# A change to a kernel

A Trainium2 kernel in raw Bass. Each change is traced through the code before it is run; then its result is given, and at the end why.

## The inputs

From the reference program:

~~~python
D_MODEL = 2048
BATCH = 1
SEQ = 256
DEPTH = 1
HEAD_DIM = 64
MIX_WIDTH = D_MODEL
SWA_WIDTH = 3 * MIX_WIDTH // 8
SWA_HEADS = SWA_WIDTH // HEAD_DIM
SWA_KV_HEADS = SWA_HEADS // 3
SWA_GROUP = SWA_HEADS // SWA_KV_HEADS
WINDOW = 128
SWA_BLOCK = 128
REL_BUCKETS = 32
REL_MAX_DIST = 128
GLA_WIDTH = 3 * MIX_WIDTH // 8
GLA_HEADS = 4
GLA_DV = GLA_WIDTH // GLA_HEADS
GLA_DK = GLA_DV // 2
GLA_LOWRANK = 16
GLA_CHUNK = 64
GATE_NORMALIZER = 16.0
GATE_LOG_MIN = -1.0
SB_WIDTH = MIX_WIDTH - SWA_WIDTH - GLA_WIDTH
SB_HEADS = SB_WIDTH // HEAD_DIM
SB_BLOCK = 128
D_FF = 4 * D_MODEL
RMS_EPS = 1e-6
NEG_INF = -1e30
PROJ_SIZES = (
    SWA_WIDTH, SWA_KV_HEADS * HEAD_DIM, SWA_KV_HEADS * HEAD_DIM,
    GLA_HEADS * GLA_DK, GLA_HEADS * GLA_DK, GLA_WIDTH, GLA_WIDTH, GLA_LOWRANK,
    SB_WIDTH, SB_WIDTH, SB_WIDTH,
)
PROJ_WIDTH = sum(PROJ_SIZES)
HEAD_DIM_2 = 128
N_Q_HEADS = 8
N_KV_HEADS = 2
GQA_GROUP = N_Q_HEADS // N_KV_HEADS
ATTN_WIDTH = N_Q_HEADS * HEAD_DIM_2
def setup_inputs(seed=0):
    out = dict(first_inputs(seed))
    for name, value in second_inputs(seed + 1).items():
        if name != "x":
            out[name + "_2"] = value
    return out
def setup_inputs(seed=0):
    import zlib
    import numpy as np
    out = dict(_drawn_inputs(seed))
    spreads = {}
    factors = {'swa_sinks': 4.109,
     'gla_gate_b': 4.218,
     'gla_norm': 3.739,
     'sb_out_norm': 2.838,
     'rel_bias_table_2': 8.0,
     'b_ada_2': 2.762,
     'pre_norm_g_2': 8.0,
     'post_norm_g_2': 8.0,
     'attn_sink_2': 8.0,
     'pool_scale_2': 8.0,
     'b_merge_2': 39.248,
     'swa_out_norm': 2.961}
    for name, (base, spread) in spreads.items():
        noise = np.random.default_rng([zlib.crc32(name.encode()), seed]).standard_normal(out[name].shape)
        drawn = base * np.exp(spread * noise) if base else spread * noise
        out[name] = __import__('jax').numpy.asarray(drawn.astype(out[name].dtype))
    for name, factor in factors.items():
        out[name] = (out[name] * factor).astype(out[name].dtype)
    return out
~~~

## The kernel

This version passes the check below. Parts that the changes do not touch are left out, as marked.

~~~python
import math
from contextlib import ExitStack
import numpy as np
import concourse.bass as bass
from concourse import mybir
from concourse.alu_op_type import AluOpType as ALU
P = 128
D_MODEL = 2048
TOK = 256
NT = TOK // P
KC = D_MODEL // P
NW = 512
D_FF = 4 * D_MODEL
EPS = 1e-6
NEG = -1e30
HD = 64
SWA_HEADS, SWA_KV, SWA_GROUP, SWA_W = 12, 4, 3, 768
GLA_HEADS, GLA_DK, GLA_DV, GLA_RANK, GLA_CHUNK = 4, 96, 192, 16, 64
SB_HEADS, SB_W = 8, 512
Q_HEADS2, KV_HEADS2, HD2 = 8, 2, 128
POOL_SIZES = (2, 4, 8, 16)
PGW = 256
PAD = max(POOL_SIZES) // 2
BUCKETS = 32
WINDOW = 128
TAB = 512
BUCKET_ROWS = BUCKETS + 1
RAW, SPLIT, AHEAD = 8, 4, 3
SUB = 2
WARM_UP = (2, 3, 4)
ADA_W = 3 * D_MODEL // 4
GRP = 32
FOLD = slice(32, 32 + GRP)
ADA_ROWS = 3 * D_MODEL // P
V_MIX, V_MLP, V_PRE, V_GAIN, V_C, V_POOL, V_FIN, V_MER, V_COLS = 0, 16, 32, 48, 64, 80, 88, 104, 136
C_ID, C_TRI, C_REV, C_SUFFIX, C_STRICT, C_NEG, C_ONES, C_CHUNK = range(8)
# ... lines 37 to 42 left out
    mats = [a == b, (a <= b) & same, (a > b) & same, a >= b, a < b,
            np.where(a < b, 0.0, NEG), np.ones((P, P)), chunk]
    mats = np.stack([np.asarray(m, np.float32) for m in mats], 1)
    def buckets(n, exact, span):
        f = np.float32
        ratio = np.log(np.maximum(n, 1).astype(f) / f(exact)).astype(f) / f(math.log(WINDOW / exact))
        large = exact + (ratio * f(span - exact)).astype(np.int32)
        return np.where(n < exact, n, np.minimum(large, span - 1))
# ... lines 51 to 54 left out
    both = np.where(-dist > 0, half, 0) + buckets(np.abs(dist), half // 2, half)
    both = np.where(np.abs(dist) <= WINDOW, both, BUCKETS)
# ... lines 57 to 65 left out
SWA_END = SWA_W + 2 * SWA_KV * HD
BLR_AT = SWA_END + 2 * GLA_HEADS * GLA_DK + 2 * GLA_HEADS * GLA_DV
SB_AT = BLR_AT + GLA_RANK
TAIL_AT = SWA_END + 4 * NW
ALL = tuple(range(KC // SUB))
IN_COLS = [(0, NW), (NW, NW), (2 * NW, SWA_END - 2 * NW),
# ... lines 72 to 75 left out
O_BANK = [2, 3, 0, 1]
IN2_TURNED = [2, 4, 4, 4, 4, 4, 4, 4, 4]
def straight_subs():
    def block(w, col, n, pairs, lhs, bank, first=True, last=True, turned=0):
        return [(w, P * SUB * p, col, n, lhs, SUB * p, bank, first and k == 0, last and k == len(pairs) - 1, turned)
                for k, p in enumerate(pairs)]
# ... lines 82 to 98 left out
STRAIGHT = straight_subs()
QUARTERS = 4
ADA_OPS = [0, 2, 4, 6, 7, 9, 11, 13, 14, 16, 18, 20, 21, 23, 25, 27, 28, 30, 32, 34, 35, 37, 39, 41, 42, 44, 46, 48,
           49, 51, 53, 55]
ADA_LOADS = [5 + 7 * _v // 2 for _v in range(16)]
MLP_SUBS, MERGE_SUBS = 8 * len(ALL), 3 * len(ALL)
PHASE = {}
# ... lines 106 to 111 left out
SUBS = _at
OUT_AT = 8 * len(IN_COLS)
HALVED = 28
SWA_PAIRS = [(0, 3), (1, 4), (2, 5), (6, 9), (7, 10), (8, 11), (12, 13), (14, 15)]
SWA_ORDER = [(0, 3, 1, 4, 2, 5), (6, 9, 7, 10, 8, 11), (0, 3, 1, 4, 2, 5, 6, 9, 7, 10, 8, 11)]
SB_ORDER = (0, 2, 1, 3)
STAGES = []
def stage(phase, slot, name, P=0, A=0, D=0, G=0):
    STAGES.append((phase, slot, name, dict(P=P, A=A, D=D, G=G)))
# ... lines 121 to 152 left out
stage("P1", 59, "sb_Q1", D=2)
stage("P1", 60, "in6", A=1)
stage("P1", 62, "sb_S1", P=1, D=2)
stage("P1", 64, "sb_W1", A=1)
stage("P1", 64, "in7", A=1)
stage("P1", 65, "sb_V1", P=1, D=1)
stage("P1", 66, "gla_A", P=1, A=1)
stage("P1", 66, "sb_N", A=2, G=2)
stage("P1", 68, "gla_B", P=1, A=3)
stage("P1", 69, "sb_M", D=1)
stage("P1", 70, "gla_K", D=2)
stage("P1", 71, "in8", A=1)
stage("P1", 72, "gla_C", P=1, A=1)
stage("P1", 74, "gla_D", D=1)
stage("P1", 75, "swa_N", A=2, G=2)
stage("P1", 77, "gla_E", P=1, A=1, D=1)
stage("P1", 78, "swa_M", D=1)
stage("P1", 79, "gla_F", P=1, D=1)
stage("P1", 79, "in9", A=1)
stage("P1", 81, "gla_G01", P=1, D=2)
stage("P1", 83, "gla_G2", P=1, D=1)
stage("P1", 86, "mix_T0", P=4, A=4, D=4)
stage("P1", 87, "in10", A=1)
stage("P1", 88, "mix_T1", P=1, A=1, D=1)
stage("P1", 89, "gla_O", P=1, A=1, G=2)
stage("P1", 90, "gla_R", A=1)
# ... lines 179 to 241 left out
    for phase, (_, _, turns) in PHASE.items():
# ... lines 243 to 254 left out
BASE, TURN, BY_SLOT = counts()
assert [s[:2] for s in STAGES] == sorted([s[:2] for s in STAGES]), "stages in the order of their slots"
def step(e, name, k, turn=None):
    phase, before_, steps = BASE[name]
    assert 0 <= k <= steps[e], (e, name, k)
    n = before_[e] + k
    return n if turn is None else turn * TURN[phase][e] + n
def done(e, name, turn=None):
    return step(e, name, BASE[name][2][e], turn)
def program(nc, t, out):
    f32, f32r = mybir.dt.float32, mybir.dt.float32r
    ACT = mybir.ActivationFunctionType
    AX = mybir.AxisListType
    ctx = ExitStack()
    with ctx:
        def sem(name):
            return ctx.enter_context(nc.semaphore(name))
        KB = 1024
        base = (nc.sbuf_base + 31) // 32 * 32
        room = nc.sbuf_usable_end - base
        ctx.enter_context(nc.sbuf_tensor("fence", [P, room // 4 - 16], f32))
        def put(name, at, shape, dt=f32):
            size = (4 * int(np.prod(shape[1:])) + 31) // 32 * 32
            assert at + size <= room - 64, (name, at, size, room)
            return nc.alloc_sbuf_tensor_at(name, shape, dt, offset=base + at), at + size
        raw, at = put("raw", 0, [P, RAW, SUB, NW])
        w_hi, at = put("w_hi", at, [P, SPLIT, SUB, NW], f32r)
        w_lo, at = put("w_lo", at, [P, SPLIT, SUB, NW], f32r)
        x, at = put("x_res", at, [P, NT, D_MODEL])
        X_AT = at
        x_pair, at = put("X_pair", at, [P, KC, 2, TOK], f32r)
        x_hi, x_lo = x_pair[:, :, 0, :], x_pair[:, :, 1, :]
        mats, at = put("mats", at, [P, 8, P])
        vecs, at = put("vecs_sb", at, [P, V_COLS])
        stat, at = put("stat", at, [P, 96])
        small, at = put("small", at, [P, 96])
        half, at = put("minus_half", at, [P, 8])
        cs, at = put("c_silu", at, [P, KC])
        ada_v, at = put("ada_v", at, [P, 2, KC])
        pre_g, at = put("pre_gain", at, [P, KC])
        sinks, at = put("sinks", at, [P, SWA_HEADS + Q_HEADS2])
        nsinks, at = put("nsinks", at, [P, SWA_HEADS + Q_HEADS2])
        AR = at
        Y_AT = (room - 64 - 32 * KB) // 32 * 32
        y_pair, _ = put("Y_pair", Y_AT, [P, KC, 2, TOK], f32r)
        y_hi, y_lo = y_pair[:, :, 0, :], y_pair[:, :, 1, :]
        swa, at = put("swa", AR, [P, NT, SWA_END])
        sbp, at = put("sbp", at, [P, NT, 3 * SB_W])
        gla, at = put("gla", at, [P, NT, SB_AT - SWA_END])
        M1_AT = at
        bias1, at = put("bias1", M1_AT, [P, SWA_HEADS, TOK])
        HT_AT = at
        heads_T, _ = put("heads_T", HT_AT, [P, 8, TOK])
        at = HT_AT + 16 * KB
        PR_AT = at
        probs, at = put("probs", PR_AT, [P, 1536])
        probs_T, at = put("probs_T", at, [P, 1536])
        soft, at = put("soft", at, [P, 1536])
        assert at <= room - 64, (at, room)
        onehot, _ = put("onehot_sb", PR_AT, [BUCKET_ROWS, 2, TAB])
        rel, _ = put("rel_sb", PR_AT + 4 * KB, [BUCKET_ROWS, SWA_HEADS + Q_HEADS2])
        tab, _ = put("tab_sb", PR_AT + 8 * KB, [SWA_HEADS, 2, TAB])
        GW = GLA_HEADS * GLA_DK
        GV = GLA_HEADS * GLA_DV
        lg, at = put("log_gate", M1_AT, [P, NT, GW])
        e_dec, at = put("e_dec", at, [P, NT, GW])
        e_inv, at = put("e_inv", at, [P, NT, GW])
        e_end, at = put("e_end", at, [P, NT, GW])
        assert at <= HT_AT
        qd_T, at = put("qd_T", HT_AT, [GLA_DK, NT, GLA_HEADS, P])
        ki_T, at = put("ki_T", at, [GLA_DK, NT, GLA_HEADS, P])
        sc_T, at = put("sc_T", at, [P, NT, GLA_HEADS, P])
        blr_T, at = put("blr_T", at, [GLA_RANK + 1, TOK])
        gw, at = put("gw_sb", at, [GLA_RANK + 1, GW])
        dec, at = put("decay", at, [GLA_DK, GLA_HEADS, 2 * NT])
        assert at <= PR_AT
        state, at = put("state", PR_AT, [GLA_DK, 3, GLA_HEADS, GLA_DV])
        k_inv, at = put("k_inv", PR_AT + 9 * KB, [P, NT, GW])
        ada_w, at = put("ada_w", AR, [P, 2, ADA_W])
        hid, at = put("hid", at, [P, NT, NW])
        x_nf, at = put("x_nf", at, [P, NT, NW])
        norm_f, at = put("norm_f", at, [P, D_MODEL])
        acc, at = put("ada_acc", at, [P, ADA_W])
        acc_T, at = put("ada_acc_T", at, [P, ADA_W])
        at = max(at, AR + 48 * KB)
        ada_sum, at = put("ada_sum", at, [P, QUARTERS * ADA_W // GRP])
        gate_T, _ = put("gate_T", at, [KC, P])
        b_ada, at = put("b_ada", at, [ADA_ROWS, P])
        post, at = put("post_gain", at, [KC, P])
        gate_v, at = put("gate_v", at, [P, KC])
        row, at = put("gate_row", at, [P, D_MODEL])
        assert at <= Y_AT, (at, Y_AT)
        y_n, _ = put("y_n", X_AT, [P, NT, D_MODEL])
        tmp_T, _ = put("tmp_T", X_AT + 16 * KB, [P, 4, NW])
# ... lines 349 to 352 left out
        w_grp, _ = put("w_grp", X_AT + 16 * KB, [P, 4, 2, PGW])
        assert at2 <= X_AT + 32 * KB
        ya, at = put("ya", AR, [P, Q_HEADS2, TOK])
        v2, at = put("v2", at, [P, NT, KV_HEADS2 * P])
        probs2_T, at = put("probs2_T", AR + 12 * KB, [P, 4, 2, P])
        ga, at = put("ga", at, [P, 8, TOK])
        yp, _ = put("yp", at, [P, 8, TOK])
        u, at = put("u", at, [P, 8, PAD + TOK + PAD])
        gp, at = put("gp", at, [P, 8, TOK])
        sums, at = put("window_sums", at, [P, 2, 2, PAD + TOK + PAD])
        assert at <= AR + 48 * KB
        pool_edge, _ = put("pool_edge", AR + 10 * KB, [P, 4, 2, PAD])
        sig, at = put("sig", AR, [P, 2, 4, TOK])
        br, _ = put("br", at, [P, 4, TOK])
        m_hi, at = put("M_hi", AR + 16 * KB, [P, KC, TOK], f32r)
        m_lo, at = put("M_lo", at, [P, KC, TOK], f32r)
        o_sb, _ = put("o_sb", AR, [P, NT, D_MODEL])
        sq, _ = put("sq", X_AT, [P, NT, NW])
        G = ctx.enter_context(nc.psum_tensor("G", [P, 2, NT, NW], f32))
        S = ctx.enter_context(nc.psum_tensor("S", [P, 4, NW], f32))
        gate_row = nc.dram_tensor("gate_scratch", (KC, P), f32, kind="Internal").ap()
        scratch = nc.dram_tensor("bias_scratch", (SWA_HEADS + Q_HEADS2, TAB), f32, kind="Internal").ap()
        ident = mats[:, C_ID, :]
        OPER = {"X": (x_hi, x_lo), "Y": (y_hi, y_lo), "M": (m_hi, m_lo)}
        PAIR = {"X": x_pair, "Y": y_pair}
        def token_bank(bank, tt):
            return G[:, bank, tt, :] if bank < 2 else S[:, 2 * (bank - 2) + tt, :]
        def turn_bank(name, k):
            return G[:, 1, k, :] if name == "res_T3" else S[:, k % 4, :]
        S_BANKS = [S[:, k, :] for k in range(4)]
        G_BANKS = [G[:, k // 2, k % 2, :] for k in range(4)]
# ... lines 384 to 387 left out
        pe_side, act_side, dve_side, pool_side = (sem(n) for n in ("pe_side", "act_side", "dve_side", "pool_side"))
        SIDE = dict(P=pe_side, A=act_side, D=dve_side, G=pool_side)
# ... lines 390 to 400 left out
        def enter(eng, name, turn=None):
            phase, before_, _ = BASE[name]
            for e in "PADG":
                if before_[e]:
                    n = before_[e]
                    eng.wait_ge(SIDE[e], n if turn is None else turn * TURN[phase][e] + n)
        def walk(eng, main, stages, ahead, first, unrolled=()):
            for phase, (at0, n, turns) in PHASE.items():
# ... lines 409 to 431 left out
        def count(s, loop, k=0):
            return s + k if loop is None else loop[0] * loop[1] + s + k
        def swa_head(h):
            p, up = next((p, h == pair[1]) for p, pair in enumerate(SWA_PAIRS) if h in pair)
            return heads_T[HD * up:HD * (up + 1), p, :]
        def moved_heads(b, to, from_):
            low, high = (to[:, 6 * HD * k:6 * HD * (k + 1)].rearrange("p (n u d) -> p u n d", u=2, d=HD) for k in range(2))
            heads = from_.rearrange("p (h d) -> p h d", d=HD)
            if b == 0:
                return [(low, heads[:, 0:6, :].rearrange("p (u n) d -> p u n d", u=2)), (high[:, 0, 0:2, :], heads[:, 6:8, :])]
            return [(high[:, 0, 2, :], heads[:, 0, :]), (high[:, 1, :, :], heads[:, 1:4, :]),
                    (to[:, SWA_W:SWA_W + SWA_KV * HD], from_[:, NW - SWA_KV * HD:])]
        def x_chunks(name):
            k = int(name[-1])
            return list(range(4 * k, 4 * k + 4))
        def mix_chunks(name):
            return {"0": [0, 1, 2, 3, 4, 5, 12, 13], "1": [14, 15], "2": list(range(6, 12))}[name[-1]]
        def last_chunks(name):
            k = int(name[-1])
            return list(range(8)) if k == 0 else [2 * k + 6, 2 * k + 7]
        def chunked(tile):
            return tile[:, :, :].rearrange("p a (c q) -> p (a c) q", q=TOK)
        right = x_nf[:, :, :].rearrange("p a (c q) -> p (a c) q", q=TOK)
        def halves_of(four, k):
            banks = S[:, :, :] if four is S else G[:, :, :, :].rearrange("p a b q -> p (a b) q")
            return banks[:, :, TOK * k:TOK * (k + 1)]
        block = ctx.enter_context(nc.Block())
        def width(s):
            a0, n0, _ = PHASE["P1"]
            return STRAIGHT["P1"][s][3] if s < a0 + n0 else NW
        @block.sync
        def _(sp):
            def load(s, loop, w, row0, col, n):
                if s >= RAW:
                    sp.wait_ge(lo_ready, count(s, loop, 1 - RAW))
                k = s % RAW
                sp.dma_start(raw[:, k, :, 0:n], w[row0:row0 + P * SUB, col].rearrange("(c p) n -> p c n", p=P)
                             ).then_inc(raw_in[k], 16)
            def load_dyn(s, loop, w, row0, col):
                sp.wait_ge(lo_ready, count(s, loop, 1 - RAW))
                k = s % RAW
                sp.dma_start(raw[:, k, :, :], w[row0, col].rearrange("(c p) n -> p c n", p=P)
                             ).then_inc(raw_in[k], 16)
            def load_x(k):
                sp.dma_start(x[:, :, NW * k:NW * (k + 1)], t["x"][:, NW * k:NW * (k + 1)]
                             .rearrange("(t p) n -> p t n", p=P)).then_inc(x_in[k], 16)
            def straight(phase):
                at0 = PHASE[phase][0]
                for s, (w, row0, col, n, *_r) in enumerate(STRAIGHT[phase]):
                    if phase == "P1" and s in (1, 3, 5):
                        load_x((s + 1) // 2)
                    load(at0 + s, None, t[w], row0, slice(col, col + n), n)
            sp.dma_start(mats[:, C_ID, :], t["mats"][:, C_ID, :]).then_inc(ident_in, 16)
            load_x(0)
            sp.dma_start(vecs[:, :], t["vecs"]).then_inc(vecs_in, 16)
# ... lines 487 to 520 left out
        def _(pe):
            def swap(out_, in_):
                return nc.tensor.transpose(out_, in_, ident)
# ... lines 524 to 555 left out
            def gemm_pair(s, loop, slot, lhs, c0, banks, first, last):
                pe.wait_ge(lo_ready, count(s, loop, 1))
                both = PAIR[lhs]
                for c in range(SUB):
                    for j, bank in enumerate(banks):
                        cut = slice(P * j, P * (j + 1))
                        nc.tensor.matmul(bank, w_hi[:, s % SPLIT, c, cut],
                                         both[:, c0 + c, :, :].rearrange("p a q -> p (a q)"),
                                         start=first and c == 0, stop=False, skip_group_check=True)
                        ins = nc.tensor.matmul(bank[:, 0:TOK], w_lo[:, s % SPLIT, c, cut], both[:, c0 + c, 0, :],
                                               start=False, stop=last and c == SUB - 1, skip_group_check=True)
                ins.then_inc(used, 1)
            def warm_up(n):
                for _ in range(n):
                    nc.tensor.matmul(S[:, 3, :], soft[:, 0:P], soft[:, 0:NW], start=True, stop=True)
            waits = {}
            def need(phase, s, e, value):
                waits.setdefault((phase, s), []).append((SIDE[e], value))
# ... lines 574 to 661 left out
            def fold(out_, c0, n):
                nc.tensor.matmul(out_, b_ada[:, :], mats[0:ADA_ROWS, C_ID, c0:c0 + n], start=True, stop=False,
                                 skip_group_check=True)
                sums = ada_sum[:, 4 * c0:4 * (c0 + n)].rearrange("p (c q) -> p q c", q=P // GRP)
                for q in range(P // GRP):
                    ins = nc.tensor.matmul(out_[GRP * q:GRP * (q + 1), :], mats[:, C_CHUNK, FOLD], sums[:, q, :],
                                           start=False, stop=True, skip_group_check=True)
                ins.then_inc(pe_side, 1)
            def cols(tile, at=0):
                return lambda c: (lambda tt: tile[:, tt, P * (c - at):P * (c - at + 1)])
            def stages(name, i):
# ... lines 673 to 688 left out
                if name.startswith("h2_T"):
                    return turn_chunks(name, cols(y_n), last_chunks(name))
                if name == "mod":
                    pe.wait_ge(b_ada_in, 16)
                    pe.wait_ge(const_in, 48)
                    pe.wait_ge(dve_side, step("D", "down2", 2, QUARTERS - 1))
                    fold(G[:, 0, 0, 0:2 * KC], 0, 2 * KC)
                    for _ in range(WARM_UP[2]):
                        nc.tensor.matmul(G[:, 0, 1, :], mats[:, C_ONES, :], norm_f[:, 0:NW], start=True, stop=True)
                    return
                if name == "sb_T0":
                    pe.wait_ge(dve_side, step("D", "swa_L2", 1))
                else:
                    enter(pe, name, i)
                if name == "bias_tab":
                    pe.wait_ge(table_in, 48)
                    nc.tensor.matmul(S[0:SWA_HEADS, 0, :], rel[:, 0:SWA_HEADS], onehot[:, 0, :], start=True, stop=True)
                    nc.tensor.matmul(S[0:Q_HEADS2, 1, :], rel[:, SWA_HEADS:], onehot[:, 1, :],
                                     start=True, stop=True).then_inc(pe_side, 1)
                elif name == "swa_T":
                    for p in range(len(SWA_PAIRS)):
                        for tt in range(NT):
                            ins = swap(S[:, p // 2, TOK * (p % 2) + P * tt:TOK * (p % 2) + P * (tt + 1)],
                                       swa[:, tt, P * p:P * (p + 1)])
                    ins.then_inc(pe_side, 1)
# ... lines 714 to 786 left out
                    at_ = BLR_AT - SWA_END
                    for tt in range(NT):
                        ins = swap(S[0:GLA_RANK, 0, P * tt:P * (tt + 1)], gla[:, tt, at_:at_ + GLA_RANK])
                    ins.then_inc(pe_side, 1)
                elif name == "gla_B":
                    pe.wait_ge(gate_w_in, 32)
                    for tt in range(NT):
                        ins = nc.tensor.matmul(S[:, 1 + tt, 0:GW], blr_T[:, P * tt:P * (tt + 1)], gw[:, :],
                                               start=True, stop=True)
                    ins.then_inc(pe_side, 1)
                elif name == "gla_C":
                    for tt in range(NT):
                        nc.tensor.matmul(S[:, tt, 0:GW], mats[:, C_TRI, :], lg[:, tt, :], start=True, stop=True)
                        nc.tensor.matmul(S[:, 2 + tt, 0:GW], mats[:, C_REV, :], lg[:, tt, :], start=True, stop=True)
                    for h in range(GLA_HEADS):
                        for tt in range(NT):
                            c_ = GW + 4 * h + 2 * tt
                            ins = nc.tensor.matmul(S[0:GLA_DK, 0, c_:c_ + 2], lg[:, tt, GLA_DK * h:GLA_DK * (h + 1)],
                                                   mats[:, C_CHUNK, 0:2], start=True, stop=True)
                    ins.then_inc(pe_side, 1)
                elif name == "gla_E":
                    for tt in range(NT):
                        for h in range(GLA_HEADS):
                            swap(S[0:GLA_DK, tt, P * h:P * (h + 1)], gla[:, tt, GLA_DK * h:GLA_DK * (h + 1)])
                            ins = swap(S[0:GLA_DK, 2 + tt, P * h:P * (h + 1)], k_inv[:, tt, GLA_DK * h:GLA_DK * (h + 1)])
                    ins.then_inc(pe_side, 1)
# ... lines 813 to 880 left out
        def _(act):
            def main(s, loop, slot, *_r):
                k = s % RAW
                n = width(s)
                v = 16 * (s // RAW + 1)
                act.wait_ge(raw_in[k], v if loop is None else loop[0] * (16 * loop[1] // RAW) + v)
                if s >= SPLIT:
                    act.wait_ge(used, count(s, loop, 1 - SPLIT))
                nc.scalar.activation(w_hi[:, s % SPLIT, :, 0:n], raw[:, k, :, 0:n], ACT.Copy).then_inc(hi_ready, 1)
            def halves(name, dst, chunks, i=None, gain=None):
                enter(act, name, i)
                if name == "x_T0":
                    act.wait_ge(vecs_in, 16)
                for k in range(len(chunks) // 2):
                    act.wait_ge(pe_side, step("P", name, k + 1, i))
                    c = chunks[2 * k]
                    if name in ("mix_T0", "mix_T1"):
                        act.wait_ge(used, OUT_AT - len(ALL) + c // SUB + 1)
                    src = turn_bank(name, k).rearrange("p (c q) -> p c q", c=2)
                    if gain is None:
                        nc.scalar.activation(dst[:, c:c + 2, :], src, ACT.Copy).then_inc(act_side, 1)
                    else:
                        for d in range(2):
                            ins = nc.scalar.activation(dst[:, c + d, :], src[:, d, :], ACT.Copy,
                                                       scale=vecs[:, gain + c + d:gain + c + d + 1])
                        ins.then_inc(act_side, 1)
            def mean_square(name, tile, n, col):
                flat = S[:, :, :].rearrange("p a b -> p (a b)")
                for tt in range(NT):
                    if tt:
                        act.wait_ge(act_side, step("A", name, tt))
                    nc.scalar.activation(flat[:, 0:n], tile(tt), ACT.Square, scale=n ** -0.5,
                                         accum_out=stat[:, col + tt:col + tt + 1]).then_inc(act_side, 1)
            def stages(name, i):
                if not BASE[name][2]["A"]:
                    return
                if name.startswith("x_T"):
                    return halves(name, x_hi, x_chunks(name), gain=V_MIX)
                if name.startswith("mix_T"):
                    return halves(name, x_hi, mix_chunks(name), gain=V_GAIN)
# ... lines 921 to 941 left out
                elif name == "bias_tab":
                    act.wait_ge(pe_side, done("P", name))
                    nc.scalar.activation(tab[:, 0, :], S[0:SWA_HEADS, 0, :], ACT.Copy)
                    nc.scalar.activation(tab[0:Q_HEADS2, 1, :], S[0:Q_HEADS2, 1, :], ACT.Copy).then_inc(act_side, 1)
                elif name[:3] == "inb":
                    b = int(name[3:])
# ... lines 948 to 962 left out
                elif name[:2] == "in":
                    b = int(name[2:])
                    act.wait_ge(used, 8 * (b + 1))
                    act.wait_ge(pool_side, done("G", "x_stat"))
                    col, n = IN_COLS[b]
                    dst, a = (swa, 0) if col < SWA_END else (sbp, SB_AT) if col >= SB_AT else (gla, SWA_END)
# ... lines 969 to 973 left out
                elif name == "swa_T":
                    act.wait_ge(pe_side, done("P", name))
                    nc.scalar.activation(heads_T[:, 0:4, :], S[:, 0:2, :].rearrange("p a (h q) -> p (a h) q", h=2),
                                         ACT.Copy).then_inc(act_side, 1)
                elif name in ("sb_T0", "sb_T1"):
                    act.wait_ge(pe_side, done("P", name))
                    p = 4 * int(name[-1])
                    nc.scalar.activation(heads_T[:, p:p + 2, :], S[:, 0, :].rearrange("p (h q) -> p h q", h=2),
                                         ACT.Copy).then_inc(act_side, 1)
                elif name[:5] == "swa_E":
                    g = int(name[-1])
# ... lines 985 to 992 left out
                elif name[:5] == "swa_S":
                    act.wait_ge(pe_side, done("P", name))
                    nc.scalar.activation(probs_T[:, 0:1024], S[:, 0:2, :].rearrange("p a b -> p (a b)"),
                                         ACT.Copy).then_inc(act_side, 1)
                elif name == "swa_N":
                    mean_square(name, lambda tt: swa[:, tt, 0:SWA_W], SWA_W, 4)
                elif name == "sb_N":
                    mean_square(name, lambda tt: sbp[:, tt, 0:SB_W], SB_W, 8)
                elif name[:4] == "sb_Z":
                    act.wait_ge(pe_side, done("P", name))
                    for dst, f in ((probs, ACT.Copy), (probs_T, ACT.Abs)):
                        nc.scalar.activation(dst[:, 0:2 * NW], S[:, 0:2, :].rearrange("p a b -> p (a b)"), f, scale=HD ** -0.5)
                        nc.scalar.activation(dst[:, 2 * NW:3 * NW].rearrange("p (a b) -> p a b", a=2), S[:, 2:4, 0:TOK], f,
                                             scale=HD ** -0.5).then_inc(act_side, 1)
                elif name[:4] == "sb_P":
                    nc.scalar.activation(probs_T[:, :], probs_T[:, :], ACT.Exp, scale=-1.0).then_inc(act_side, 1)
                    act.wait_ge(act_side, step("A", name, 1))
                    nc.scalar.activation(soft[:, :], probs_T[:, :], ACT.Ln, bias=1.0).then_inc(act_side, 1)
                elif name[:4] == "sb_W":
                    nc.scalar.activation(probs_T[:, :], probs[:, :], ACT.Exp).then_inc(act_side, 1)
                elif name == "gla_A":
                    act.wait_ge(pe_side, done("P", name))
                    nc.scalar.activation(blr_T[0:GLA_RANK, :], S[0:GLA_RANK, 0, 0:TOK], ACT.Copy).then_inc(act_side, 1)
                elif name == "gla_B":
                    act.wait_ge(pe_side, done("P", name))
                    nc.scalar.activation(e_dec[:, :, :], S[:, 1:3, 0:GW], ACT.Abs).then_inc(act_side, 1)
                    act.wait_ge(act_side, step("A", name, 1))
                    nc.scalar.activation(e_inv[:, :, :], e_dec[:, :, :], ACT.Exp, scale=-1.0).then_inc(act_side, 1)
                    act.wait_ge(act_side, step("A", name, 2))
                    nc.scalar.activation(e_end[:, :, :], e_inv[:, :, :], ACT.Ln, bias=1.0).then_inc(act_side, 1)
                elif name == "gla_C":
# ... lines 1024 to 1029 left out
                elif name == "gla_E":
                    act.wait_ge(pe_side, done("P", name))
                    nc.scalar.activation(qd_T[:, :, :, :], S[0:GLA_DK, 0:2, :].rearrange("p t (h q) -> p t h q", h=4),
                                         ACT.Copy).then_inc(act_side, 1)
                elif name == "gla_O":
                    act.wait_ge(pe_side, done("P", name))
# ... lines 1036 to 1049 left out
                elif name[:2] == "up":
                    b = int(name[2:])
                    act.wait_ge(used, count(PHASE["P2"][0], (i, MLP_SUBS), 8 * (b + 1)))
                    nc.scalar.activation(right[:, :, :], halves_of((S, G)[b % 2], 1), ACT.Copy).then_inc(act_side, 1)
                elif name[:3] == "hid":
                    b = int(name[3:])
                    act.wait_ge(dve_side, done("D", f"up{b}", i))
                    nc.scalar.activation(x_hi[:, 4 * b:4 * b + 4, :], chunked(hid), ACT.Copy).then_inc(act_side, 1)
                elif name[:4] == "down":
                    n = int(name[4:])
# ... lines 1060 to 1078 left out
                elif name[:5] == "win_S":
                    act.wait_ge(pe_side, done("P", name))
                    nc.scalar.activation(probs2_T[:, 0:2, :, :], S[:, 0, :].rearrange("p (h k q) -> p h k q", h=2, k=2),
                                         ACT.Copy).then_inc(act_side, 1)
                elif name == "pool_W":
                    act.wait_ge(pe_side, done("P", name))
                    nc.scalar.activation(yp[:, 0:4, :], S[:, 0:2, :].rearrange("p a (c q) -> p (a c) q", q=TOK),
                                         ACT.Copy).then_inc(act_side, 1)
                elif name[:2] in ("ya", "yp"):
                    n, c = int(name[-1]), 8 * (name[1] == "p")
                    act.wait_ge(dve_side, step("D", name, 1))
                    nc.scalar.activation(x_hi[:, c + 4 * n:c + 4 * n + 4, :], (yp if c else ya)[:, 4 * n:4 * n + 4, :],
                                         ACT.Copy).then_inc(act_side, 1)
                elif name in ("gate_a", "gate_p"):
                    k = 0 if name == "gate_a" else 1
# ... lines 1094 to 1106 left out
                elif name == "fin_1":
                    act.wait_ge(pool_side, done("G", "o3_1"))
                    nc.scalar.activation(o_sb[:, 1, 0:NW], o_sb[:, 1, 0:NW], ACT.Copy, scale=stat[:, 59:60]).then_inc(act_side, 1)
                elif name[0] == "o":
                    n = int(name[1:])
# ... lines 1112 to 1125 left out
        def _(dve):
            def main(s, loop, slot, phase=None, i=None, local=None):
                k, n = s % RAW, width(s)
                dve.wait_ge(hi_ready, count(s, loop, 1))
                nc.vector.tensor_tensor(w_lo[:, s % SPLIT, :, 0:n], raw[:, k, :, 0:n], w_hi[:, s % SPLIT, :, 0:n],
                                        ALU.subtract).then_inc(lo_ready, 1)
                if phase == "P2" and local in ADA_OPS:
                    v, hf = ADA_OPS.index(local) // 2, ADA_OPS.index(local) % 2
# ... lines 1134 to 1142 left out
            def halves(name, hi, lo, chunks, i=None, gain=None):
# ... lines 1144 to 1146 left out
                for k in range(len(chunks) // 2):
# ... lines 1148 to 1150 left out
                    if gain is None:
                        nc.vector.tensor_tensor(lo[:, c:c + 2, :], src, hi[:, c:c + 2, :],
                                                ALU.subtract).then_inc(dve_side, 1)
                    else:
                        for d in range(2):
# ... lines 1156 to 1159 left out
            def add_halves(dst, four):
                banks = four[:, :, :].rearrange("p b (h q) -> p b q h", h=2) if four is S else \
                    four[:, :, :, :].rearrange("p a b (h q) -> p (a b) q h", h=2)
                return nc.vector.tensor_reduce(dst, banks, axis=AX.X, op=ALU.add)
            def wide(ap, n):
                return ap.unsqueeze(2).broadcast_to([ap.shape[0], ap.shape[1], n])
            def softmax_max(name, parts, dst, nh, sink0, scale):
                for src, to, bias in parts:
                    ins = nc.vector.scalar_tensor_tensor(to, src, scale, bias, ALU.mult, ALU.add)
                ins.then_inc(dve_side, 1)
                dve.wait_ge(dve_side, step("D", name, 1))
                nc.vector.tensor_reduce(small[:, 0:nh], dst, axis=AX.X, op=ALU.max).then_inc(dve_side, 1)
                dve.wait_ge(dve_side, step("D", name, 2))
                nc.vector.scalar_tensor_tensor(small[:, 12:12 + nh], small[:, 0:nh], -1.0, nsinks[:, sink0:sink0 + nh],
                                               ALU.mult, ALU.min).then_inc(dve_side, 1)
                dve.wait_ge(dve_side, step("D", name, 3))
                nc.vector.tensor_tensor(small[:, 24:24 + nh], sinks[:, sink0:sink0 + nh], small[:, 12:12 + nh],
                                        ALU.add).then_inc(dve_side, 1)
            def softmax_sum(name, nh):
                first_step = 1 if name[:5] == "win_M" else 2
                nc.vector.tensor_tensor(small[:, 60:60 + nh], small[:, 36:36 + nh], small[:, 48:48 + nh],
                                        ALU.add).then_inc(dve_side, 1)
                dve.wait_ge(dve_side, step("D", name, first_step))
                nc.vector.reciprocal(small[:, 72:72 + nh], small[:, 60:60 + nh]).then_inc(dve_side, 1)
            def stages(name, i):
# ... lines 1185 to 1207 left out
                if name.startswith("h2_T"):
                    at_ = 4 if name == "h2_T0" else 0
                    enter(dve, name)
                    for k in range(len(last_chunks(name)) // 2):
# ... lines 1212 to 1216 left out
                        nc.vector.tensor_tensor(y_lo[:, c:c + 2, :], whole, y_hi[:, c:c + 2, :],
                                                ALU.subtract).then_inc(dve_side, 1)
                if name[:3] == "h2_":
                    return
# ... lines 1221 to 1267 left out
                elif name[:4] == "sb_Q":
                    nc.vector.scalar_tensor_tensor(soft[:, :], probs[:, :], 0.0, soft[:, :], ALU.max, ALU.add).then_inc(dve_side, 1)
                    dve.wait_ge(dve_side, step("D", name, 1))
                    strict = mats[:, C_STRICT, :].unsqueeze(1).broadcast_to([P, 4, P])
                    a = soft[:, 0:1024].rearrange("p (h q) -> p h q", h=4)[:, :, 0:P]
                    b = soft[:, 1024:1536].rearrange("p (h q) -> p h q", h=4)
                    nc.vector.tensor_tensor(a, a, strict, ALU.mult)
                    nc.vector.tensor_tensor(b, b, strict, ALU.mult).then_inc(dve_side, 1)
                elif name[:4] == "sb_S":
                    dve.wait_ge(pe_side, done("P", name))
                    nc.vector.tensor_tensor(probs[:, :], probs[:, :], S[:, 0:3, :].rearrange("p a b -> p (a b)"),
                                            ALU.subtract).then_inc(dve_side, 1)
                    dve.wait_ge(dve_side, step("D", name, 1))
                    neg = mats[:, C_NEG, :].unsqueeze(1).broadcast_to([P, 4, P])
                    a = probs[:, 0:1024].rearrange("p (h q) -> p h q", h=4)[:, :, 0:P]
                    b = probs[:, 1024:1536].rearrange("p (h q) -> p h q", h=4)
                    nc.vector.tensor_tensor(a, a, neg, ALU.add)
                    nc.vector.tensor_tensor(b, b, neg, ALU.add).then_inc(dve_side, 1)
                elif name[:4] == "sb_V":
                    dve.wait_ge(pe_side, done("P", name))
                    c = 4 * HD * int(name[-1])
                    nc.vector.tensor_copy(sbp[:, :, c:c + 4 * HD], S[:, 3, :].rearrange("p (t n) -> p t n", t=2)).then_inc(dve_side, 1)
                elif name == "gla_K":
                    nc.vector.scalar_tensor_tensor(lg[:, :, :], S[:, 1:3, 0:GW], 0.0, e_end[:, :, :], ALU.min, ALU.subtract
                                                   ).then_inc(dve_side, 1)
                    dve.wait_ge(dve_side, step("D", name, 1))
                    nc.vector.tensor_scalar(lg[:, :, :], lg[:, :, :], 1.0 / 16.0, -1.0, ALU.mult, ALU.max).then_inc(dve_side, 1)
                elif name == "gla_D":
                    q_, k_ = gla[:, :, 0:GW], gla[:, :, GW:2 * GW]
                    nc.vector.scalar_tensor_tensor(q_, q_, GLA_DK ** -0.5, e_dec[:, :, :], ALU.mult, ALU.mult)
                    nc.vector.tensor_tensor(k_inv[:, :, :], k_, e_inv[:, :, :], ALU.mult)
# ... lines 1299 to 1303 left out
                elif name == "gla_F":
                    dve.wait_ge(pe_side, done("P", name))
                    nc.vector.tensor_tensor(sc_T[:, :, :, :].rearrange("p t h q -> p (t h) q"),
                                            S[:, 0:2, :].rearrange("p t (h q) -> p (t h) q", h=4),
                                            mats[:, C_TRI, :].unsqueeze(1).broadcast_to([P, 8, P]), ALU.mult).then_inc(dve_side, 1)
                elif name[:5] == "gla_G":
                    n = int(name[-1])
# ... lines 1311 to 1345 left out
                elif name[:3] == "hid":
                    b = int(name[3:])
                    dve.wait_ge(act_side, done("A", name, i))
                    nc.vector.tensor_tensor(x_lo[:, 4 * b:4 * b + 4, :], chunked(hid), x_hi[:, 4 * b:4 * b + 4, :],
                                            ALU.subtract).then_inc(dve_side, 1)
                elif name == "mlp_rms":
                    nc.vector.tensor_reduce(stat[:, 40:42], stat[:, 32:40].rearrange("p (t n) -> p t n", t=2), axis=AX.X,
# ... lines 1353 to 1378 left out
                                            op=ALU.add).then_inc(dve_side, 1)
                    dve.wait_ge(dve_side, step("D", name, 1))
                    nc.vector.tensor_scalar(stat[:, 84:86], stat[:, 80:82], EPS, None, ALU.add).then_inc(dve_side, 1)
                    dve.wait_ge(dve_side, step("D", name, 2))
                    nc.vector.scalar_tensor_tensor(stat[:, 86:88], stat[:, 84:86], EPS, stat[:, 82:84],
                                                   ALU.mult, ALU.add).then_inc(dve_side, 1)
                elif name[:5] == "x_fin":
                    tt = int(name[-1])
                    nc.vector.scalar_tensor_tensor(x[:, tt, :], x[:, tt, :], stat[:, 84 + tt:85 + tt], norm_f[:, :],
                                                   ALU.mult, ALU.mult).then_inc(dve_side, 1)
                elif name == "vectors":
                    dve.wait_ge(const_in, 48)
                    nc.vector.tensor_scalar(nsinks[:, :], sinks[:, :], -1.0, None, ALU.mult)
                    nc.vector.tensor_tensor(pre_g[:, :], vecs[:, V_PRE:V_PRE + KC], vecs[:, V_FIN:V_FIN + KC],
                                            ALU.mult).then_inc(dve_side, 1)
                elif name == "gate_sum":
                    dve.wait_ge(pe_side, done("P", name))
                    nc.vector.tensor_copy(gate_v[:, :], S[:, 0, 0:KC]).then_inc(dve_side, 1)
                elif name == "gate_row":
                    dve.wait_ge(pe_side, done("P", name))
                    dve.wait_ge(post_in, 16)
                    nc.vector.tensor_tensor(gate_T[:, :], S[0:KC, 1, 0:P], post[:, :], ALU.mult).then_inc(dve_side, 1)
                elif name[:5] == "win_L":
                    g = int(name[-1])
                    dve.wait_ge(pe_side, done("P", name))
# ... lines 1404 to 1423 left out
                elif name in ("pool_0", "pool_1", "pool_2", "pool_3"):
# ... lines 1425 to 1441 left out
                    nc.vector.scalar_tensor_tensor(mid, total, 1.0 / POOL_SIZES[g], mid,
                                                   ALU.mult, ALU.subtract).then_inc(dve_side, 1)
                elif name == "pool_W":
                    dve.wait_ge(pe_side, done("P", name))
                    nc.vector.tensor_copy(yp[:, 4:8, :], S[:, 2:4, :].rearrange("p a (c q) -> p (a c) q", q=TOK)).then_inc(dve_side, 1)
                elif name[:2] in ("ya", "yp"):
# ... lines 1448 to 1457 left out
                    nc.vector.tensor_tensor(x_lo[:, c + n:c + n + 4, :], y[:, n:n + 4, :], x_hi[:, c + n:c + n + 4, :],
                                            ALU.subtract).then_inc(dve_side, 1)
                elif name in ("gate_a", "gate_p"):
                    k = 0 if name == "gate_a" else 1
# ... lines 1462 to 1498 left out
                else:
                    raise AssertionError(name)
            nc.vector.memset(soft[:, 0:NW], 0.0).then_inc(zeros_ready, 1)
            walk(dve, main, stages, AHEAD, AHEAD)
        @block.gpsimd
        def _(pool):
            def one_over_rms(name, src, dst, n, k0=0):
                nc.gpsimd.tensor_scalar(stat[:, dst:dst + n], stat[:, src:src + n], EPS, None, ALU.add).then_inc(pool_side, 1)
                pool.wait_ge(pool_side, step("G", name, k0 + 1))
                nc.gpsimd.tensor_tensor(stat[:, dst:dst + n], stat[:, dst:dst + n], half[:, 0:n], ALU.pow).then_inc(pool_side, 1)
            def load(dst, src, arrived):
                pool.dma_start(dst, src).then_inc(arrived, 16)
            def skewed(at_, heads):
                ap = scratch[:, :]
                return bass.AP(tensor=ap.tensor, offset=at_, ap=[[1, P], [TAB, heads], [1, TOK]])
# ... lines 1514 to 1528 left out
            enter(pool, "x_stat")
            pool.wait_ge(act_side, done("A", "x_stat"))
            one_over_rms("x_stat", 0, 2, 2)
            enter(pool, "gla_ones")
# ... lines 1533 to 1564 left out
            with pool.Fori(0, QUARTERS) as i:
# ... lines 1566 to 1571 left out
                nc.gpsimd.tensor_tensor(m_lo[:, bass.ds(i * 4, 4), :], sig[:, 0, :, :], m_hi[:, bass.ds(i * 4, 4), :],
                                        ALU.subtract).then_inc(pool_side, 1)
            for tt in range(NT):
                pool.wait_ge(dve_side, step("D", f"o3_{tt}", 2))
# ... lines 1576 to 1578 left out
WEIGHTS = ("w_in", "w_out", "w_mlp_in", "w_mlp_out", "w_ada_2", "w_in_2", "w_merge_2", "w_branch_attn_2",
           "w_branch_pool_2", "w_out_2", "w_pool_group_2", "gla_gate_w")
def kernel(**inputs):
# ... lines 1582 to 1584 left out
    def by_feature(v):
        return v.reshape(-1, P).T
    gains = np.concatenate([a["swa_out_norm"][0]] + [a["gla_norm"][0]] * GLA_HEADS + [a["sb_out_norm"][0]])
    mats, onehot, pool_m = constants()
# ... lines 1589 to 1598 left out
    t = {k: nc.dram_tensor(f"in_{k}", v.shape, mybir.dt.from_np(v.dtype), kind="ExternalInput").ap()
         for k, v in arrays.items()}
    out = nc.dram_tensor("out", (TOK, D_MODEL), mybir.dt.float32, kind="ExternalOutput").ap()
# ... lines 1602 to 1605 left out
~~~

## The check

Each version is built for the chip and then run in the instruction-level simulator with its race detector on. The run must end, and the outputs must be finite and agree with the reference within bounds. A version can fail by a data race, a semaphore race, a deadlock, NaN or inf, wrong values, a read of memory that it has not written, or a refusal by the build. The simulator fills memory that was never written with NaN and refuses most reads of bytes that still belong to an earlier tile.

## Change 1, to the kernel above

~~~diff
--- before.py
+++ after.py
@@ -162,8 +162,9 @@
 stage("P1", 69, "sb_M", D=1)
 stage("P1", 70, "gla_K", D=2)
 stage("P1", 71, "in8", A=1)
-stage("P1", 72, "gla_C", P=1, A=1)
-stage("P1", 74, "gla_D", D=1)
+stage("P1", 71, "gla_H", A=1, D=1)
+stage("P1", 73, "gla_C", P=1, A=1)
+stage("P1", 75, "gla_D", D=1)
 stage("P1", 75, "swa_N", A=2, G=2)
 stage("P1", 77, "gla_E", P=1, A=1, D=1)
 stage("P1", 78, "swa_M", D=1)
@@ -310,6 +311,7 @@
         probs, at = put("probs", PR_AT, [P, 1536])
         probs_T, at = put("probs_T", at, [P, 1536])
         soft, at = put("soft", at, [P, 1536])
+        sum_m, at = put("sum_mats", at, [P, 2, P], f32r)
         assert at <= room - 64, (at, room)
         onehot, _ = put("onehot_sb", PR_AT, [BUCKET_ROWS, 2, TAB])
         rel, _ = put("rel_sb", PR_AT + 4 * KB, [BUCKET_ROWS, SWA_HEADS + Q_HEADS2])
@@ -317,7 +319,9 @@
         GW = GLA_HEADS * GLA_DK
         GV = GLA_HEADS * GLA_DV
         lg, at = put("log_gate", M1_AT, [P, NT, GW])
+        lg_hi, _ = put("log_gate_hi", at, [P, NT, GW], f32r)
         e_dec, at = put("e_dec", at, [P, NT, GW])
+        lg_lo, _ = put("log_gate_lo", at, [P, NT, GW], f32r)
         e_inv, at = put("e_inv", at, [P, NT, GW])
         e_end, at = put("e_end", at, [P, NT, GW])
         assert at <= HT_AT
@@ -698,6 +702,8 @@
                     return
                 if name == "sb_T0":
                     pe.wait_ge(dve_side, step("D", "swa_L2", 1))
+                elif name == "gla_E":
+                    pe.wait_ge(dve_side, done("D", "gla_D"))
                 else:
                     enter(pe, name, i)
                 if name == "bias_tab":
@@ -796,8 +802,10 @@
                     ins.then_inc(pe_side, 1)
                 elif name == "gla_C":
                     for tt in range(NT):
-                        nc.tensor.matmul(S[:, tt, 0:GW], mats[:, C_TRI, :], lg[:, tt, :], start=True, stop=True)
-                        nc.tensor.matmul(S[:, 2 + tt, 0:GW], mats[:, C_REV, :], lg[:, tt, :], start=True, stop=True)
+                        for m in range(2):
+                            for half_ in (lg_hi, lg_lo):
+                                nc.tensor.matmul(S[:, 2 * m + tt, 0:GW], sum_m[:, m, :], half_[:, tt, :],
+                                                 start=half_ is lg_hi, stop=half_ is lg_lo, skip_group_check=True)
                     for h in range(GLA_HEADS):
                         for tt in range(NT):
                             c_ = GW + 4 * h + 2 * tt
@@ -1008,6 +1016,9 @@
                     nc.scalar.activation(probs_T[:, :], probs_T[:, :], ACT.Exp, scale=-1.0).then_inc(act_side, 1)
                     act.wait_ge(act_side, step("A", name, 1))
                     nc.scalar.activation(soft[:, :], probs_T[:, :], ACT.Ln, bias=1.0).then_inc(act_side, 1)
+                elif name == "gla_H":
+                    act.wait_ge(dve_side, done("D", "gla_K"))
+                    nc.scalar.activation(lg_hi[:, :, :], lg[:, :, :], ACT.Copy).then_inc(act_side, 1)
                 elif name[:4] == "sb_W":
                     nc.scalar.activation(probs_T[:, :], probs[:, :], ACT.Exp).then_inc(act_side, 1)
                 elif name == "gla_A":
@@ -1283,6 +1294,9 @@
                     b = probs[:, 1024:1536].rearrange("p (h q) -> p h q", h=4)
                     nc.vector.tensor_tensor(a, a, neg, ALU.add)
                     nc.vector.tensor_tensor(b, b, neg, ALU.add).then_inc(dve_side, 1)
+                elif name == "gla_H":
+                    dve.wait_ge(act_side, done("A", name))
+                    nc.vector.tensor_tensor(lg_lo[:, :, :], lg[:, :, :], lg_hi[:, :, :], ALU.subtract).then_inc(dve_side, 1)
                 elif name[:4] == "sb_V":
                     dve.wait_ge(pe_side, done("P", name))
                     c = 4 * HD * int(name[-1])
@@ -1388,6 +1402,7 @@
                                                    ALU.mult, ALU.mult).then_inc(dve_side, 1)
                 elif name == "vectors":
                     dve.wait_ge(const_in, 48)
+                    nc.vector.tensor_copy(sum_m[:, :, :], mats[:, C_TRI:C_REV + 1, :])
                     nc.vector.tensor_scalar(nsinks[:, :], sinks[:, :], -1.0, None, ALU.mult)
                     nc.vector.tensor_tensor(pre_g[:, :], vecs[:, V_PRE:V_PRE + KC], vecs[:, V_FIN:V_FIN + KC],
                                             ALU.mult).then_inc(dve_side, 1)
~~~

### Trace

1. Hunks in order.
- Stage table: new `gla_H` (A=1, D=1) at slot 71 after `in8`. `gla_C` moves 72→73 and `gla_D` 74→75, listed before `swa_N` (75). This shifts the `act_side` and `dve_side` counts.
- New SBUF `sum_m` [P, 2, P] f32r after `soft`.
- New `lg_hi` (f32r) on the bytes of `e_dec`, and `lg_lo` (f32r) on the bytes of `e_inv`.
- PE: `gla_E` drops `enter` and waits only on `dve_side >= done("D", "gla_D")`.
- PE `gla_C`: two fp32 matmuls per `tt` become four f32r matmuls into S banks 0–3.
- ACT `gla_H`: waits on `gla_K`, writes `lg_hi`.
- DVE `gla_H`: waits on ACT's `gla_H`, writes `lg_lo`.
- DVE `vectors`: copies `mats[:, 1:3, :]` into `sum_m`.

2. Stage order. The assert compares `(phase, slot)` pairs: 70, 71, 71, 73, 75, 75, 77 is still sorted. `counts` is partly left out. By its use in `enter`, `before_[e]` counts the increments of stages listed earlier. The two new branches give one increment each, matching A=1, D=1.

3. Dispatch. On ACT, "gla_H" meets none of the printed earlier tests, among them `name[:3] == "inb"`, `name[:2] == "in"`, `"swa_E"`, `"sb_Z"`, `"sb_P"`. Some branches are left out. The chains begin after left-out lines (921–941, 1221–1267), and `sb_W` on ACT and `gla_K` on DVE carry no entry wait of their own, so their entry waits sit there. The new branches add explicit waits for their own producers.

4. Space. `sum_m` adds 2·128·4 = 1024 bytes per partition. From `AR`:
- `swa` 2·1280·4 = 10240, `sbp` 12288, `gla` 2·2320·4 = 18560.
- `bias1` 12288, heads region 16384, three buffers of 6144 = 18432.
- Sum 88192, now 89216.

The other layout forces `at >= AR + 48 KB`. It then adds `ada_sum` 768, `b_ada` 512, `post` 512, `gate_v` 64 and `row` 8192, giving 59200. It asserts this `<= Y_AT`, with another 32768 above, so `room - 64 >= AR + 91968`. The new total of 89216 fits with 2752 bytes to spare.

5. Does anything overwrite `sum_m` between `vectors` and `gla_C`? It spans `PR_AT + 18432` to `+19456`.
- `tab` ends at 8192 + 4096 = 12288.
- `state` ends at 9216.
- `k_inv` ends at 9216 + 3072 = 12288.

All three stay below it. `y_pair` does cover those bytes, since it fills the top 32 KiB, just as it covers `soft`. The printed writer of `y_lo` is `h2_T`, which follows `mod` and the MLP quarters. The slot of `vectors` is left out, but it also writes `nsinks`, which `softmax_max` reads in the SWA stages (`swa_L2` precedes `sb_T0`). So it runs before slot 59, and `sum_m` is written under its own name well before slot 73.

6. Is the `sum_m` write ordered before PE's read? The copy has no increment, but it is issued before the `pre_g` instruction, which increments `dve_side`. The Trainium skill, PSUM — Partial Sum Buffer, states that the ScalarE and VectorE queues are strict FIFO. PE's `enter(pe, "gla_C")` waits on a `dve_side` count far beyond `vectors`. The source `mats` is covered by `dve.wait_ge(const_in, 48)`, the same wait PE uses before reading `C_CHUNK` in `mod`. The two neighbouring instructions touch `nsinks` and `pre_g`, which are disjoint from `sum_m`.

7. ACT `gla_H` writes `lg_hi` over `e_dec`. The last reader of those bytes is ACT's Exp in `gla_B` (step 2). DVE's `gla_K` reads `e_end`, written at step 3 after `act.wait_ge(act_side, step("A", name, 2))`. `done("D", "gla_K")` therefore lies after that read and after the final write of `lg`. The wait closes both the read-after-write on `lg` and the write-after-read on `e_dec`.

8. DVE `gla_H` reads `lg` and `lg_hi` and writes over `e_inv`. `dve.wait_ge(act_side, done("A", name))` follows ACT's copy, which itself followed `gla_K` step 2. That chain orders DVE's own earlier write of `lg` and the Ln read of `e_inv`. Both inputs start at partition 0. The f32 − f32r → f32r form matches the `w_lo` split in operand types.

9. PE `gla_C`, by hand.
- tt=0: m=0 → bank 0, m=1 → bank 2.
- tt=1: m=0 → bank 1, m=1 → bank 3.

These are the old banks, with TRI in `sum_m[:, 0]` and REV in `sum_m[:, 1]`. Each group is hi with `start=True`, then lo adding onto columns 0:384, back to back, with no other start in that bank between them. The small matmuls into bank 0, columns 384 to 399, come afterwards. Their `start=True` clears bits but not data, so the finished sums survive. N = 384 fits one bank, and both operands are f32r. The 0/1 matrices are exact, and hi + lo restores `lg` closely. `enter` now includes the A and D increments of `gla_H`.

10. ACT `gla_C` (body left out) rewrites `e_dec` and `e_inv`, which PE now reads as `lg_hi` and `lg_lo`. It consumes the PSUM sums, so it must follow `done("P", "gla_C")`. That increment sits on the last matmul. The Trainium skill, TensorE: Matmul & The Clock Gate, states that matmuls end in program order, so all reads of hi and lo are finished. `gla_D` reads `e_dec` and `e_inv` under those names after that rewrite.

11. The removed `enter` on `gla_E`. It held waits on P, A, D and G counts of all earlier stages, and only D through `gla_D` remains.
- P: `gla_C` completion is implied through ACT `gla_C` and `gla_D`.
- A through `gla_C`: `gla_D` consumes `e_dec`, so its completion implies that ACT has read banks 0–3 for those outputs. The single A increment closes that stage.
- PE's inputs `gla[:, :, 0:GW]` and `k_inv` are `gla_D`'s outputs.
- G: `sb_N` and `swa_N` touch `stat` and `half` only.
- A of `swa_N`: examined next.

12. What does ACT write in `swa_N`? `mean_square` sets `flat = S[:, :, :].rearrange("p a b -> p (a b)")` and writes `flat[:, 0:n]` with n = 768. That covers all of S bank 0 and columns 0:256 of bank 1, on 128 partitions, twice. PE's `gla_E` writes `S[0:GLA_DK, tt, ...]` and `S[0:GLA_DK, 2 + tt, ...]`, so banks 0 and 1 are shared. In the old code `enter(pe, "gla_E")` waited for both A steps of `swa_N`.

13. Does another wait restore that order? `gla_D` is listed before `swa_N`, so its `before_["A"]` excludes those two steps, and `done("D", "gla_D")` says nothing of them. On entry ACT's `swa_N` waits at most for the same `gla_D` count, so ACT and PE are released by one event. Between slots 75 and 77 PE's stream loop waits on `lo_ready`, which comes from `hi_ready`. An ACT `main` issued after `swa_N` would chain them. However, DVE's walk is called with `AHEAD` = 3, and `SPLIT` = 4 slots allow the splits to run ahead. If stages sit at the same offset, the subs PE needs up to slot 77 were split before the slot-75 stage. `walk` and ACT's call are partly left out, so no printed line gives this chain. ACT's own `gla_E` waits on PE, which is the opposite direction.

14. Forecast. Steps 4–10 close. The printed code leaves ACT's Square writes into S banks 0–1 in `swa_N` unordered against PE's transposes into the same banks in `gla_E`. The missing order is structural, so the race detector should report it on any schedule. Corrupted `qd_T` values would only follow from it. The remaining doubt is an indirect chain through `hi_ready` and `lo_ready` inside the left-out `walk`. A data race on PSUM is expected first.

Verdict before the run: it fails with a data race (chance of passing: 25 in 100).

### Result

The version failed with a data race.

~~~text
PsumBankConflict: PSUM bank conflict (core 0): Activation WRITE(S) and the earlier PE WRITE(S) both use PSUM bank 4, partitions 0-31, and nothing orders them: the earlier instruction is PE instruction #1180 and engine Activation is only synchronized with PE instructions through #1137.
Prior Instruction I-2807 :  PE Matmult out=[dt.float32@S_set+384:[[2048, 96], [1, 128]]] in=[dt.float32@mats_54_set:[[1024, 128], [1, 128]], dt.float32@gla_67_set+288:[[4640, 128], [1, 96]]] start_tensor_calc=True stop_tensor_calc=True is_transpose=True tile_size=(128, 128) tile_position=(0, 0) 
Current Instruction I-10870 : ACT Activation wait:S[pool_side]>=5 out=[dt.float32@S_set:[[2048, 128], [1, 768]], dt.float32@stat_56_set+4:[[96, 128], [1, 1]]] in=[dt.float32@swa_65_set:[[2560, 128], [1, 768]], 0, 0.03608439182435161, 0] func=ActivationFunctionType.Square  update:S[act_side]++1
~~~

## Trying a fix

Steps 12 and 13 found it: Activation's 768-column Square is `swa_N`, PE #1180 a transpose of `gla_E`, and ACT is synchronized only through PE #1137. A repair must make `gla_E` wait for both `act_side` increments of `swa_N`; the narrowed wait can stay beside that.

~~~diff
--- before.py
+++ after.py
@@ -705,4 +705,5 @@
                 elif name == "gla_E":
                     pe.wait_ge(dve_side, done("D", "gla_D"))
+                    pe.wait_ge(act_side, done("A", "swa_N"))
                 else:
                     enter(pe, name, i)
~~~

The added count is reached only after the second Square, so the transposes into S banks 0 and 1 follow both writes. `swa_N` is listed before `gla_E` and has A=2, and the removed `enter` demanded the same count, so a new deadlock is unlikely. No space or stage count changes. The remaining doubt is a later fault that the stop at `swa_N` hid, such as a reuse of the bytes of `sum_m` in left-out lines. Chance of passing: 88 in 100.

The patched version passed the check.

The run confirms that waiting for both `act_side` increments of `swa_N` removes the conflict, though the patched version was not run on a chip. This cures the fault. The words "A repair must" were too strong: listing `swa_N` after `gla_E`, so that the Squares follow ACT's copy into `qd_T`, would also order this pair (not run). The wait gives up the overlap of `gla_E` with the Squares, also for the `k_inv` transposes into banks 2 and 3, which `swa_N` does not write. The f32r split stays. No later fault showed, and the doubt about `sum_m` rested on left-out lines.

## Why change 1 failed

The deciding rule comes from the message and from the Trainium skill, PSUM — Partial Sum Buffer: accesses of two engines to one bank and quadrant must be ordered by a semaphore. Before the change, `enter(pe, name, i)` supplied that order for `gla_E`.

A chip is exposed too (not run). That page states that such an overlap raises a collision error, and a late Square write would overwrite the transposes that ACT copies into `qd_T`.

The trace in hindsight. The forecast was right, and steps 12 and 13 decided it.

One statement is false. Step 13 says that ACT "waits at most for the same `gla_D` count", but the Square also carries `wait:S[pool_side]>=5`, a wait on Pool's count.

The first result settles the doubt of steps 13 and 14: no chain through `hi_ready` and `lo_ready` orders the pair. The patched version passes and keeps every line cleared in steps 4–10.

Steps 2, 3, 5 (slot of `vectors`), 7 (entry wait of `gla_K`), 10, 11 and 13 rested on left-out lines. Step 6 assumed that `const_in` covers `C_TRI` and `C_REV`.

To carry over. When a full stage-entry wait is narrowed to one producer's count, list every earlier stage whose increments drop out and check each for reads or writes, not ordered by another wait, that conflict with the stage's accesses to a PSUM bank and quadrant or to SBUF bytes. Include the throwaway main output of an activation that is run only for `accum_out`.
